# Two-branch gated attention block with residual layer norm

A Trainium2 kernel in raw Bass for eight cores, and a series of changes to it. Each change is traced through the code, then its result is given.

`Sched.op` records every instruction with the keys that it reads and writes, and `emit` replays one stream per engine, turning dependencies into waits on one counter per compute engine and on rings of DMA semaphores. Between compute instructions of one engine other than TensorE, `_need_sync` keeps the wait only up to eight positions apart. The first phase projects, normalises and rotates sixteen 128-row tiles into `QB` and `KB`; then the loop over `all_b` runs four windows of attention batches, with scores on TensorE, `exp` on ScalarE, `bias` on VectorE and sums in PSUM banks 4 and 5. In each trip `pump` issues matmuls from `fill` (queries, gates, projections and output rows). `tick` then runs deferred work such as epilogue steps, layer norm, and loads and stores of the `XB` slots.

## The inputs

The reference program's inputs, by name, type and shape, before any split over the cores:

~~~text
x: float32 [8, 2048, 1024]
w_in: float32 [1, 1024, 4608]
b_gate: float32 [1, 2048]
sink_a: float32 [1, 8]
qnorm_b: float32 [1, 64]
knorm_b: float32 [1, 64]
w_proj_a: float32 [1, 512, 1024]
w_proj_b: float32 [1, 512, 1024]
w_out: float32 [1, 1024, 1024]
ln_g: float32 [1, 1024]
ln_b: float32 [1, 1024]
~~~

## The kernel

This version passes the check below.

~~~python
import contextlib
import numpy as np
import concourse.bass as bass
import concourse.mybir as mybir
from concourse.bass_utils import run_bass_kernel_spmd
F32 = mybir.dt.float32
BF16 = mybir.dt.bfloat16
F32R = mybir.dt.float32r
AF = mybir.ActivationFunctionType
ALU = mybir.AluOpType
SEQ = 2048
DM = 1024
QK_EPS = 1e-6
LN_EPS = 1e-5
DN_ALPHA = 2.0 ** 0.25
ENGS = ("pe", "act", "dve", "pool", "sp")
DMA_POOL = {"sp": 12, "pool": 12, "act": 4}
class Op:
    __slots__ = ("idx", "eng", "fn", "dma", "deps", "signal", "cnt", "pos", "dsem", "dval")
    def __init__(self, idx, eng, fn, dma):
        self.idx = idx
        self.eng = eng
        self.fn = fn
        self.dma = dma
        self.deps = ()
        self.signal = False
        self.cnt = 0
        self.pos = 0
        self.dsem = None
        self.dval = 0
class Sched:
    def __init__(self, nc):
        self.nc = nc
        self.ops = []
        self.last_w = {}
        self.rd_eng = {}
        self.rd_dma = {}
    def op(self, eng, fn, reads=(), writes=(), dma=False):
        o = Op(len(self.ops), eng, fn, dma)
        deps = set()
        for r in reads:
            w = self.last_w.get(r)
            if w is not None:
                deps.add(w)
            if r[0] == "PS":
                deps.update(v for q, v in self.rd_eng.get(r, {}).items() if q != eng)
        for k in writes:
            w = self.last_w.get(k)
            if w is not None:
                deps.add(w)
            deps.update(self.rd_eng.get(k, {}).values())
            deps.update(self.rd_dma.get(k, ()))
        o.deps = tuple(sorted(deps))
        for r in reads:
            if dma:
                self.rd_dma.setdefault(r, []).append(o.idx)
            else:
                self.rd_eng.setdefault(r, {})[eng] = o.idx
        for k in writes:
            self.last_w[k] = o.idx
            self.rd_eng[k] = {}
            self.rd_dma[k] = []
        self.ops.append(o)
        return o
    def _need_sync(self, p, o):
        if p.eng == o.eng and not o.dma:
            if p.eng == "pe":
                return False
            if o.pos - p.pos > 8:
                return False
        return True
    def emit(self, es):
        nc = self.nc
        ops = self.ops
        streams = {e: [] for e in ENGS}
        for o in ops:
            o.pos = len(streams[o.eng])
            streams[o.eng].append(o)
        for o in ops:
            for d in o.deps:
                p = ops[d]
                if p.dma:
                    continue
                if self._need_sync(p, o):
                    p.signal = True
        for e in ENGS:
            c = 0
            for o in streams[e]:
                if o.dma:
                    continue
                if o.signal:
                    c += 1
                o.cnt = c
        esem = {e: es.enter_context(nc.semaphore(f"es_{e}")) for e in ("pe", "act", "dve", "pool")}
        dsems = {q: [es.enter_context(nc.semaphore(f"ds_{q}{i}")) for i in range(n)]
                 for q, n in DMA_POOL.items()}
        for q, n in DMA_POOL.items():
            k = 0
            for o in streams[q]:
                if o.dma:
                    o.dsem = (q, k % n)
                    o.dval = 16 * (k // n + 1)
                    k += 1
        def run_stream(e, engobj):
            waited = {}
            def wait(semkey, sem, val):
                if waited.get(semkey, 0) >= val:
                    return
                waited[semkey] = val
                engobj.wait_ge(sem, val)
            for o in streams[e]:
                for d in o.deps:
                    p = ops[d]
                    if p.dma:
                        wait(("d",) + p.dsem, dsems[p.dsem[0]][p.dsem[1]], p.dval)
                    elif self._need_sync(p, o):
                        wait(("e", p.eng), esem[p.eng], p.cnt)
                if o.dma:
                    sem = dsems[o.dsem[0]][o.dsem[1]]
                    if o.dval > 16:
                        wait(("d",) + o.dsem, sem, o.dval - 16)
                    o.fn(engobj).then_inc(sem, 16)
                else:
                    ins = o.fn(engobj)
                    if o.signal:
                        ins.then_inc(esem[e], 1)
            if e in DMA_POOL:
                last = {}
                for o in streams[e]:
                    if o.dma:
                        last[o.dsem] = o.dval
                for k, v in last.items():
                    wait(("d",) + k, dsems[k[0]][k[1]], v)
        block = es.enter_context(nc.Block())
        @block.sync
        def _(eng):
            run_stream("sp", eng)
        @block.tensor
        def _(eng):
            run_stream("pe", eng)
        @block.scalar
        def _(eng):
            run_stream("act", eng)
        @block.vector
        def _(eng):
            run_stream("dve", eng)
        @block.gpsimd
        def _(eng):
            run_stream("pool", eng)
def build_program():
    nc = bass.Bass("TRN2", target_bir_lowering=False)
    d_xT = nc.dram_tensor("xT", [4, 128, 4096], F32, kind="ExternalInput").ap()
    d_x = nc.dram_tensor("x", [SEQ, DM], F32, kind="ExternalInput").ap()
    d_ws = nc.dram_tensor("ws", [128, 8192], F32, kind="ExternalInput").ap()
    d_wg = nc.dram_tensor("wg", [7, 128, 4096], F32, kind="ExternalInput").ap()
    d_wpa = nc.dram_tensor("wpa", [128, 4096], F32, kind="ExternalInput").ap()
    d_wpb = nc.dram_tensor("wpb", [128, 4096], F32, kind="ExternalInput").ap()
    d_wo = nc.dram_tensor("wo", [128, 8192], F32, kind="ExternalInput").ap()
    d_cvec = nc.dram_tensor("cvec", [128, 20], F32, kind="ExternalInput").ap()
    d_gqk = nc.dram_tensor("gqk", [128, 128], F32, kind="ExternalInput").ap()
    d_lng = nc.dram_tensor("lng", [128, DM], F32, kind="ExternalInput").ap()
    d_lnb = nc.dram_tensor("lnb", [128, DM], F32, kind="ExternalInput").ap()
    d_cs = nc.dram_tensor("cs", [128, 1024], F32, kind="ExternalInput").ap()
    d_bias = nc.dram_tensor("biasA", [128, 8 * 384], F32, kind="ExternalInput").ap()
    d_ident = nc.dram_tensor("ident", [128, 128], F32, kind="ExternalInput").ap()
    d_out = nc.dram_tensor("out", [SEQ, DM], F32, kind="ExternalOutput").ap()
    with contextlib.ExitStack() as es:
        def sb(name, shape, dt):
            return es.enter_context(nc.sbuf_tensor(name, shape, dt))
        XT = sb("XT", [128, 4, 8, 512], BF16)
        SZR = sb("SZ", [128, 4096], F32)
        QB = sb("QB", [128, 4, 4, 512], BF16)
        KB = sb("KB", [128, SEQ], BF16)
        VX = sb("VX", [128, 16, 256], BF16)
        ONES = sb("ONES", [128, 32], BF16)
        WROT = sb("WROT", [128, 2, 8, 512], BF16)
        WR = sb("WR", [128, 8192], F32)
        PT = sb("PT", [128, 6, 2, 512], BF16)
        G = sb("G", [128, 5, 512], F32)
        O = sb("O", [128, 2, 512], F32)
        R = sb("R", [128, 2, 512], F32)
        TR = sb("TR", [128, 2, 256], F32)
        D = sb("D", [128, 2, 2, 8], F32)
        QA = sb("QA", [128, 2, 4, 512], BF16)
        KA = sb("KA", [128, SEQ], BF16)
        BIASC = sb("BIASC", [128, 8, 768], BF16)
        T = sb("T", [128, 4096], F32)
        LNG = sb("LNG", [128, DM], F32)
        LNB = sb("LNB", [128, DM], F32)
        CV = sb("CV", [128, 20], F32)
        CVH = sb("CVH", [128, 16], F32)
        ESINK = sb("ESINK", [128, 4], F32)
        IDENT = sb("IDENT", [128, 128], BF16)
        GQK = sb("GQK", [128, 128], F32)
        SS = sb("SS", [128, 2, 10], F32)
        RS = sb("RS", [128, 2, 10], F32)
        STT = sb("STT", [128, 2, 12], F32)
        MV = sb("MV", [128, 2, 2], F32)
        SM = sb("SM", [128, 2, 4], F32)
        NHALF = sb("NHALF", [128, 1], F32)
        SCR = sb("SCR", [128, 12], F32)
        PS = es.enter_context(nc.psum_tensor("PS", [128, 8, 512], F32))
        PSF = PS[:].rearrange("p b f -> p (b f)")
        WS = SZR[:].bitcast(BF16).rearrange("p (k c) -> p k c", k=8)
        SZ = SZR[:].bitcast(BF16).rearrange("p (n c t) -> p n c t", n=2, c=8)
        TAB = T[:, 0:4096].rearrange("p (a t d) -> p a t d", a=4, t=16)
        MT = T[:, 0:2048].bitcast(BF16).rearrange("p (c t) -> p c t", c=8)
        XB = [T[:, 2048 + 1024 * i:3072 + 1024 * i] for i in range(2)]
        QBF = QB[:].rearrange("p n c t -> p n (c t)").bitcast(F32)
        QAF = QA[:].rearrange("p n c t -> p n (c t)").bitcast(F32)
        XB += [QBF[:, i, :] for i in range(3)] + [QAF[:, i, :] for i in range(2)]
        WPA = WR[:, 0:2048].bitcast(BF16).rearrange("p (c o) -> p c o", c=4)
        WPB = WR[:, 2048:4096].bitcast(BF16).rearrange("p (c o) -> p c o", c=4)
        WO = WR[:, 4096:8192].bitcast(BF16).rearrange("p (c o) -> p c o", c=8)
        CS = WR[:, 0:1024].rearrange("p (a t d) -> p a t d", a=2, t=16)
        SQ = [WR[:, 1024 + 640 * i:1664 + 640 * i] for i in range(2)]
        RA = [WR[:, 2304 + 640 * i:2944 + 640 * i] for i in range(2)]
        RB = [WR[:, 3584 + 640 * i:4224 + 640 * i] for i in range(2)]
        RC = [WR[:, 4864 + 640 * i:5504 + 640 * i] for i in range(2)]
        QO = [WR[:, 6144 + 320 * i:6464 + 320 * i].bitcast(BF16) for i in range(2)]
        RG_SZ, RG_W, RG_T = ("RG", "SZ"), ("RG", "W"), ("RG", "T")
        RG_Q0, RG_Q1 = ("RG", "Q0"), ("RG", "Q1")
        RG_B = [("RG", "B", n) for n in range(4)]
        RG_B0, RG_B1, RG_B2 = RG_B[0:3]
        RG_Q = [RG_Q0, RG_Q1]
        s = Sched(nc)
        def pk(b, h=None):
            return [("PS", b, 0), ("PS", b, 1)] if h is None else [("PS", b, h)]
        def mm(out, lhsT, rhs, start, stop, reads, writes, skip=False):
            s.op("pe", lambda e: e.matmul(out, lhsT=lhsT, rhs=rhs, start=start, stop=stop, skip_group_check=skip),
                 reads=reads, writes=writes)
        def act(out, in_, func, reads, writes, bias=None, scale=None):
            kw = {}
            if bias is not None:
                kw["bias"] = bias
            if scale is not None:
                kw["scale"] = scale
            s.op("act", lambda e: e.activation(out=out, in_=in_, func=func, **kw), reads=reads, writes=writes)
        def tt(eng, out, in0, in1, op, reads, writes):
            s.op(eng, lambda e: e.tensor_tensor(out=out, in0=in0, in1=in1, op=op), reads=reads, writes=writes)
        def stt(out, in0, scalar, in1, op0, op1, reads, writes):
            s.op("dve", lambda e: e.scalar_tensor_tensor(out=out, in0=in0, scalar=scalar, in1=in1, op0=op0, op1=op1),
                 reads=reads, writes=writes)
        def dma(eng, out, in_, reads, writes):
            s.op(eng, lambda e: e.dma_start(out=out, in_=in_), reads=reads, writes=writes, dma=True)
        sw_n = [0]
        def switch(rg):
            k = sw_n[0]
            sw_n[0] += 1
            s.op("dve", lambda e: e.memset(SCR[:, k:k + 1], 0.0), writes=[rg])
        def load_ws(kc, after=()):
            dma("pool", WS[:, kc, :], d_ws[:, kc * 1024:(kc + 1) * 1024], [RG_SZ] + list(after), [("WS", kc)])
        def load_xt(n, k0, k1, after=()):
            dma("pool", XT[:, n, k0:k1, :], d_xT[n, :, k0 * 512:k1 * 512].rearrange("p (k t) -> p k t", t=512),
                list(after), [("XT", n, k) for k in range(k0, k1)])
        def wg_piece(g, slot, q):
            dma("pool", WROT[:, slot, 2 * q:2 * q + 2, :],
                d_wg[g, :, q * 1024:(q + 1) * 1024].rearrange("p (k c) -> p k c", c=512), [], [("W", slot, q)])
        bg = []
        def background(fn, tag=None):
            bg.append((tag, fn))
        slow = []
        def flush(tag):
            k = max([i for i, b_ in enumerate(bg) if b_[0] == tag], default=-1)
            for _ in range(k + 1):
                bg.pop(0)[1]()
        def load_wg(i):
            for q in range(4):
                background((lambda q: lambda: wg_piece(seq[i], i % 2, q))(q), ("WG", i))
        dma("sp", CV[:], d_cvec, [], [("CV",)])
        dma("sp", CS, d_cs.rearrange("p (a t d) -> p a t d", a=2, t=16), [RG_W], [("CS",)])
        dma("sp", GQK[:], d_gqk, [], [("GQK",)])
        load_ws(0)
        load_xt(0, 0, 2)
        load_ws(1)
        load_ws(2)
        load_xt(0, 2, 4)
        s.op("pool", lambda e: e.memset(ONES[:], 1.0), writes=[("ONES",)])
        s.op("pool", lambda e: e.memset(NHALF[:], -0.5), writes=[("NHALF",)])
        load_ws(3, [("WS", 0)])
        load_ws(4, [("WS", 0)])
        load_xt(0, 4, 6, [("WS", 1)])
        load_ws(5, [("WS", 2)])
        load_ws(6, [("XT", 0, 2)])
        load_xt(0, 6, 8, [("WS", 3)])
        load_ws(7, [("WS", 4)])
        dma("pool", IDENT[:], d_ident, [], [("IDENT",)])
        load_xt(1, 0, 4, [("WS", 5)])
        load_xt(1, 4, 8, [("WS", 6)])
        act(ESINK[:], CV[:, 16:20], AF.Exp, reads=[("CV",)], writes=[("ESINK",)])
        s.op("dve", lambda e: e.tensor_scalar_mul(out=CVH[:], in0=CV[:, 0:16], scalar1=0.5),
             reads=[("CV",)], writes=[("CVH",)])
        for qk in range(2):
            for hf in range(2):
                g_own = GQK[:, 64 * qk + 32 * hf:64 * qk + 32 * hf + 32].unsqueeze(1).to_broadcast([128, 16, 32])
                tt("dve", TAB[:, qk, :, 32 * hf:32 * hf + 32], CS[:, 0], g_own, ALU.mult,
                   [("GQK",), ("CS",), RG_T, RG_W], [("TAB", qk, hf)])
                stt(TAB[:, 2 + qk, :, 32 * hf:32 * hf + 32], CS[:, 1], 1.0 if hf == 0 else -1.0, g_own,
                    ALU.mult, ALU.mult, [("GQK",), ("CS",), RG_T, RG_W], [("TAB", 2 + qk, hf)])
        KTAB = [("TAB", a, h) for a in range(4) for h in range(2)]
        def s_part(t, kc, bk, part):
            n, tt_ = t // 4, t % 4
            xs = XT[:, n, kc, tt_ * 128:(tt_ + 1) * 128]
            rd = [("XT", n, kc), ("WS", kc), RG_SZ]
            if part == 0:
                mm(PS[:, bk, 0:512], xs, WS[:, kc, 0:512], kc == 0, kc == 7, rd, pk(bk))
            elif part == 1:
                mm(PS[:, bk + 1, 0:384], xs, WS[:, kc, 512:896], kc == 0, kc == 7, rd, pk(bk + 1))
            else:
                mm(PS[:, bk + 1, 384:512], WS[:, kc, 896:1024], xs, kc == 0, kc == 7, rd, pk(bk + 1))
        def s_mm(t, bk):
            for part in (1, 2, 0) if t > 3 else (1, 0):
                for kc in range(8):
                    s_part(t, kc, bk, part)
        def ka_first(kc):
            mm(PS[:, 4, :], WS[:, kc, 896:1024], XT[:, 0, kc, :], kc == 0, kc == 7,
               [("XT", 0, kc), ("WS", kc), RG_SZ], pk(4))
        def s_copy(t, bk):
            act(VX[:, t, :], PS[:, bk + 1, 128:384], AF.Copy, pk(bk + 1), [("V", t)])
            if t > 3:
                act(KA[:, t * 128:(t + 1) * 128], PS[:, bk + 1, 384:512], AF.Copy, pk(bk + 1), [("KA", t)])
        def s_rope(t, bk):
            i = t % 2
            pq = PSF[:, bk * 512:bk * 512 + 640]
            for qk, lo, nh in ((0, 0, 8), (1, 512, 2)):
                for a, dst, kd in ((0, RA[i], "RA"), (2, RB[i], "RB")):
                    tab = TAB[:, a + qk, t, :].unsqueeze(1).to_broadcast([128, nh, 64])
                    tt("dve", dst[:, lo:lo + nh * 64].rearrange("p (h d) -> p h d", d=64),
                       pq[:, lo:lo + nh * 64].rearrange("p (h d) -> p h d", d=64), tab, ALU.mult,
                       pk(bk + qk) + KTAB + [RG_W, RG_T], [(kd, i, qk)])
            act(SQ[i], pq, AF.Square, pk(bk) + pk(bk + 1) + [RG_W], [("SQ", i)], scale=0.125)
            ra = RA[i].rearrange("p (h s d) -> p h s d", s=2, d=32)
            rb = RB[i].rearrange("p (h s d) -> p h s d", s=2, d=32)
            rc = RC[i].rearrange("p (h s d) -> p h s d", s=2, d=32)
            for hf in range(2):
                tt("pool", rc[:, :, hf, :], ra[:, :, hf, :], rb[:, :, 1 - hf, :], ALU.add,
                   [("RA", i, 0), ("RA", i, 1), ("RB", i, 0), ("RB", i, 1), RG_W], [("RC", i, hf)])
        def s_stat(t):
            i = t % 2
            s.op("dve", lambda e: e.tensor_reduce(out=SS[:, i, :], in_=SQ[i].rearrange("p (h d) -> p h d", d=64),
                                                  axis=mybir.AxisListType.X, op=ALU.add),
                 reads=[("SQ", i), RG_W], writes=[("SS", i)])
            act(RS[:, i, :], SS[:, i, :], AF.Ln, [("SS", i)], [("RS", i)], bias=QK_EPS, scale=1.0)
            act(RS[:, i, :], RS[:, i, :], AF.Exp, [("RS", i)], [("RS", i)], scale=-0.5)
        def s_final(t):
            i = t % 2
            tt("dve", QO[i].rearrange("p (h d) -> p h d", d=64), RC[i].rearrange("p (h d) -> p h d", d=64),
               RS[:, i, :].unsqueeze(2).to_broadcast([128, 10, 64]), ALU.mult,
               [("RC", i, 0), ("RC", i, 1), ("RS", i), RG_W], [("QO", i)])
        def s_tr(t, bk):
            i = t % 2
            ptr = PSF[:, bk * 512:bk * 512 + 320].bitcast(BF16)
            for c in range(5):
                o_, i_ = ptr[:, c * 128:(c + 1) * 128], QO[i][:, c * 128:(c + 1) * 128]
                s.op("pe", (lambda o_, i_: lambda e: e.transpose(o_, i_, IDENT[:]))(o_, i_),
                     reads=[("QO", i), ("IDENT",), RG_W], writes=pk(bk))
            act(QB[:, t // 4, :, (t % 4) * 128:(t % 4 + 1) * 128], ptr[:, 0:512].rearrange("p (c t) -> p c t", c=4),
                AF.Copy, pk(bk) + [RG_B[t // 4]], [("QB", t)])
            act(KB[:, t * 128:(t + 1) * 128], ptr[:, 512:640], AF.Copy, pk(bk), [("KB", t)])
        dense_rr = [0]
        banks = [6, 7]
        def dense_bank():
            dense_rr[0] += 1
            return banks[(dense_rr[0] - 1) % len(banks)]
        fill = []
        done = set()
        final_done = set()
        cur = [None]
        def pump(n):
            k = 0
            while k < n:
                if cur[0] is None:
                    if not fill:
                        return k
                    bank = dense_bank()
                    tag, mms, fin = fill.pop(0)
                    if tag[0] == "PJ":
                        while any((4 * tag[1] + c_, tag[3]) not in final_done for c_ in range(4)):
                            tick()
                    cur[0] = [tag, mms, fin, bank, 0]
                tag, mms, fin, bank, i = cur[0]
                mms[i](bank)
                cur[0][4] += 1
                k += 1
                if cur[0][4] == len(mms):
                    cur[0] = None
                    done.add(tag)
                    if fin is not None:
                        fin(bank)
            return k
        def ensure(tags):
            while any(t_ not in done for t_ in tags):
                assert pump(1) == 1, tags
        def wx_mms(wv, wkeys, f0, n, rg):
            def one(kc):
                def go(bank):
                    mm(PS[:, bank, :], wv[:, kc, f0:f0 + 128], XT[:, n, kc, :], kc == 0, kc == 7,
                       [wkeys(kc), ("XT", n, kc)] + rg, pk(bank))
                return go
            return [one(kc) for kc in range(8)]
        def q_wrot(gi, f, n):
            mms = wx_mms(WROT[:, gi % 2], lambda kc: ("W", gi % 2, kc // 2), f * 128, n, [])
            def first(bank):
                flush(("WG", gi))
                first_mm(bank)
            first_mm = mms[0]
            mms[0] = first
            return mms
        def add_qa(slot, c, n, after=None):
            def fin(bank):
                s.op("dve", lambda e: e.tensor_copy(out=QA[:, n % 2, c, :], in_=PS[:, bank, :]),
                     reads=pk(bank) + [RG_Q[n % 2]], writes=[("QA", c, n % 2)])
                if after is not None:
                    after()
            fill.append((("QA", c, n), q_wrot(slot, c, n), fin))
        g_rr = [0]
        def next_g():
            g_rr[0] += 1
            return (g_rr[0] - 1) % 5
        def add_z(slot, m, c, n, after=None):
            ch = 4 * m + c
            def fin(bank):
                gi = next_g()
                act(G[:, gi, :], PS[:, bank, :], AF.Tanh, pk(bank), [("G", gi)], scale=0.5)
                stt(SZ[:, n % 2, ch, :], G[:, gi, :], 1.0, PS[:, bank, :], ALU.add, ALU.mult,
                    pk(bank) + [("G", gi), RG_SZ], [("SZ", ch, n % 2)])
                if after is not None:
                    after()
            fill.append((("Z", ch, n), q_wrot(slot, c, n), fin))
        def add_p3(slot, o, n, after=None):
            gs = {}
            def fin_gate(w):
                def fin(bank):
                    gs[w] = next_g()
                    act(G[:, gs[w], :], PS[:, bank, :], AF.Tanh, pk(bank) + [("CVH",)], [("G", gs[w])],
                        bias=CVH[:, 8 * w + o:8 * w + o + 1], scale=0.5)
                    if w == 1 and after is not None:
                        after()
                return fin
            def fin_proj(w):
                def fin(bank):
                    gi = gs[w]
                    stt(G[:, gi, :], G[:, gi, :], 1.0, PS[:, bank, :], ALU.add, ALU.mult, pk(bank) + [("G", gi)], [("G", gi)])
                    if w == 1:
                        tt("dve", MT[:, o, :], G[:, gs[0], :], G[:, gs[1], :], ALU.add,
                           [("G", gs[0]), ("G", gs[1]), RG_T], [("MT", o)])
                return fin
            def proj_mms(w):
                wv, kw = (WPA, "WPA") if w == 0 else (WPB, "WPB")
                def one(kc):
                    def go(bank):
                        mm(PS[:, bank, :], wv[:, kc, o * 128:(o + 1) * 128], SZ[:, n % 2, 4 * w + kc, :],
                           kc == 0, kc == 3, [(kw, kc), ("SZ", 4 * w + kc, n % 2), RG_W, RG_SZ], pk(bank))
                    return go
                return [one(kc) for kc in range(4)]
            return ([(("GT", w, o, n), q_wrot(slot, 2 * w + o % 2, n), fin_gate(w)) for w in range(2)],
                    [(("PJ", w, o, n), proj_mms(w), fin_proj(w)) for w in range(2)])
        now = [0]
        due = {}
        def later(k, fn):
            due.setdefault(now[0] + k, []).append(fn)
        def tick():
            now[0] += 1
            for fn in due.pop(now[0], []):
                fn()
            if bg:
                bg.pop(0)[1]()
            elif slow:
                slow.pop(0)()
        xb_keys = lambda i: [("XB", i, 0), ("XB", i, 1)]
        def xslot(t):
            return t % 3 if t < 9 else t - 6 if t < 12 else t - 12 if t < 15 else 6
        def xrg(t):
            return {2: RG_B0, 3: RG_B1, 4: RG_B2, 5: RG_Q0, 6: RG_Q1}.get(xslot(t), RG_T)
        x_next = {0: 3, 1: 4, 2: 5, 3: 6, 4: 7, 5: 8, 6: 12, 7: 13, 8: 14}
        def load_x(t):
            i = xslot(t)
            dma("sp", XB[i], d_x[t * 128:(t + 1) * 128, :], [xrg(t)], xb_keys(i))
        def add_wo(t):
            i, st, rg = xslot(t), t % 2, xrg(t)
            xb = XB[i]
            def mms(h):
                def one(kc):
                    def go(bank):
                        mm(PS[:, bank, :], MT[:, kc, (t % 4) * 128:(t % 4 + 1) * 128], WO[:, kc, h * 512:(h + 1) * 512],
                           kc == 0, kc == 7, [("MT", kc), ("WO", kc), RG_W, RG_T], pk(bank))
                    return go
                return [one(kc) for kc in range(8)]
            def fin(h):
                def go(bank):
                    xh = xb[:, h * 512:(h + 1) * 512]
                    stt(xh, xh, 4.0 * DN_ALPHA, PS[:, bank, :], ALU.mult, ALU.add,
                        pk(bank) + [("XB", i, h), rg], [("XB", i, h)])
                    s.op("dve", lambda e: e.bn_stats(out=STT[:, st, 6 * h:6 * h + 6], in_=xh),
                         reads=[("XB", i, h), rg], writes=[("STT", st, h)])
                    if h == 1:
                        stats()
                return go
            def stats():
                s.op("dve", lambda e: e.bn_aggr(out=MV[:, st, :], in_=STT[:, st, :]),
                     reads=[("STT", st, 0), ("STT", st, 1)], writes=[("MV", st)])
                s.op("dve", lambda e: e.tensor_scalar_add(out=SM[:, st, 0:1], in0=MV[:, st, 1:2], scalar1=16.0 * LN_EPS),
                     reads=[("MV", st)], writes=[("SM", st, 0)])
                tt("pool", SM[:, st, 1:2], SM[:, st, 0:1], NHALF[:], ALU.pow, [("SM", st, 0), ("NHALF",)], [("SM", st, 1)])
                if t in (12, 13, 15):
                    s.op("dve", lambda e: e.tensor_scalar(out=SM[:, st, 2:3], in0=MV[:, st, 0:1], scalar1=SM[:, st, 1:2],
                                                          scalar2=-1.0, op0=ALU.mult, op1=ALU.mult),
                         reads=[("MV", st), ("SM", st, 1)], writes=[("SM", st, 2)])
                if t < 12:
                    later(2, norm)
                elif t < 15:
                    later(1, norm)
                else:
                    norm()
            def part(lo, hi):
                ks = [("XB", i, h) for h in range(lo, hi)]
                return slice(512 * lo, 512 * hi), ks
            def gain(lo, hi):
                sl, ks = part(lo, hi)
                stt(xb[:, sl], xb[:, sl], MV[:, st, 0:1], LNG[:, sl], ALU.subtract, ALU.mult,
                    ks + [("MV", st), ("LNG",), rg], ks)
            def back(lo, hi):
                sl, ks = part(lo, hi)
                stt(xb[:, sl], xb[:, sl], SM[:, st, 1:2], LNB[:, sl], ALU.mult, ALU.add,
                    ks + [("SM", st, 1), ("LNB",), rg], ks)
            def scale(lo, hi):
                sl, ks = part(lo, hi)
                act(xb[:, sl], xb[:, sl], AF.Identity, ks + [("SM", st, 1), ("SM", st, 2), rg], ks,
                    bias=SM[:, st, 2:3], scale=SM[:, st, 1:2])
            def affine(eng, tab, key, op, lo, hi):
                sl, ks = part(lo, hi)
                tt(eng, xb[:, sl], xb[:, sl], tab[:, sl], op, ks + [key, rg], ks)
            def send(lo, hi):
                sl, ks = part(lo, hi)
                dma("sp", d_out[t * 128:(t + 1) * 128, sl], xb[:, sl], ks + [rg], [])
            def norm():
                if t in (12, 13):
                    scale(0, 2)
                    affine("pool", LNG, ("LNG",), ALU.mult, 0, 2)
                    later(4, shift)
                elif t < 15:
                    gain(0, 2)
                    later(1, store)
                else:
                    gain(0, 1)
                    scale(1, 2)
                    back(0, 1)
                    send(0, 1)
                    affine("dve", LNG, ("LNG",), ALU.mult, 1, 2)
                    affine("dve", LNB, ("LNB",), ALU.add, 1, 2)
                    send(1, 2)
            def shift():
                affine("dve", LNB, ("LNB",), ALU.add, 0, 2)
                send(0, 2)
            def store():
                back(0, 2)
                send(0, 2)
                if t in x_next:
                    later(6, lambda: load_x(x_next[t]))
            for h in range(2):
                fill.append((("WO", t, h), mms(h), fin(h)))
        biasv = d_bias.rearrange("p (h q) -> p h q", h=8)
        def load_bias():
            for r in range(2):
                dma("pool", BIASC[:, :, r * 384:(r + 1) * 384], biasv, [], [("BIAS", r)])
        def load_wp():
            for w_, d_, k_, n in ((WPA, d_wpa, "WPA", 4), (WPB, d_wpb, "WPB", 4), (WO, d_wo, "WO", 8)):
                for q in range(n):
                    slow.append((lambda w_, d_, k_, q: lambda: dma(
                        "pool", w_[:, q, :], d_[:, q * 1024:(q + 1) * 1024], [RG_W], [(k_, q)]))(w_, d_, k_, q))
        def s_post(p):
            if p < 16:
                s_rope(p, sbk[p])
            if 0 < p:
                s_final(p - 1)
            if p < 16:
                s_stat(p)
        seq = [0, 1, 2] + [0, 3, 4, 5, 6, 1, 2] * 2 + [3, 4, 5, 6] * 2
        seq_n = [0]
        def group():
            i = seq_n[0]
            seq_n[0] += 1
            def after():
                if i + 2 < len(seq):
                    load_wg(i + 2)
            return seq[i], i, after
        def add_qas(ns):
            g, slot, after = group()
            assert g == 0
            for n in ns:
                for c in range(4):
                    add_qa(slot, c, n, after if (n, c) == (ns[-1], 3) else None)
        def add_zs(m, ns):
            g, slot, after = group()
            assert g == 2 - m
            for n in ns:
                for c in range(4):
                    add_z(slot, m, c, n, after if (n, c) == (ns[-1], 3) else None)
        sbk = {t: 2 * ((t + 3) % 4) for t in range(16)}
        for kc in range(8):
            for t in range(3):
                s_part(t, kc, sbk[t], 1)
                s_part(t, kc, sbk[t], 0)
            ka_first(kc)
        s_copy(0, sbk[0])
        act(KA[:, 0:512], PS[:, 4, :], AF.Copy, pk(4), [("KA", t) for t in range(4)])
        s_copy(1, sbk[1])
        s_post(0)
        load_xt(2, 0, 8)
        s_copy(2, sbk[2])
        s_post(1)
        s_mm(3, sbk[3])
        s_copy(3, sbk[3])
        for t in range(4, 16):
            s_tr(t - 4, sbk[t - 4])
            s_mm(t, sbk[t])
            s_post(t - 2)
            s_copy(t, sbk[t])
            if t == 4:
                load_xt(3, 0, 8)
            if t == 7:
                load_wg(0)
                flush(("WG", 0))
            if t == 9:
                load_wg(1)
                flush(("WG", 1))
            if t == 11:
                load_bias()
        switch(RG_SZ)
        g_qa, g_zb = group(), group()
        for n in range(2):
            for c in range(4):
                add_qa(g_qa[1], c, n, g_qa[2] if (n, c) == (1, 3) else None)
            for c in range(4):
                add_z(g_zb[1], 1, c, n, g_zb[2] if (n, c) == (1, 3) else None)
        add_zs(0, [0, 1])
        XBK, YBK = 4, 5
        st_n = [0]
        it_n = [0]
        class Step:
            def __init__(self, it, kind, c, Q, idx, last):
                self.it, self.kind, self.c, self.Q, self.idx, self.last = it, kind, c, Q, idx, last
                k = st_n[0]
                st_n[0] += 1
                self.pair = 2 * (k % 2)
                self.slot = k % 6
                if kind == "B":
                    self.parts = [(idx, 0, 512)]
                else:
                    b = 4 * Q
                    ps = [[(b - 1, 0, 128), (b + 2, 128, 512)], [(b, 0, 256), (b + 3, 256, 512)],
                          [(b + 1, 0, 384), (b + 4, 384, 512)]][idx]
                    self.parts = [p_ for p_ in ps if 0 <= p_[0] < 16]
                self.lo, self.hi = self.parts[0][1], self.parts[-1][2]
            def scores(self):
                Q, c = self.Q, self.c
                for j, a, b in self.parts:
                    for h in range(2):
                        rows = slice(64 * h, 64 * h + 64)
                        js = slice(j * 128, (j + 1) * 128)
                        if self.kind == "B":
                            lh, rh = KB[rows, js], QB[rows, Q, c, a:b]
                            rd = [("KB", j), RG_B[Q]] + [("QB", t) for t in range(4 * Q, 4 * Q + 4)]
                        else:
                            lh, rh = KA[rows, js], QA[rows, Q % 2, c, a:b]
                            rd = [("KA", j), ("QA", c, Q % 2), RG_Q[Q % 2]]
                        mm(PS[:, self.pair + h, a:b], lh, rh, True, True, rd, pk(self.pair + h))
            def exp(self):
                lo, hi, p_ = self.lo, self.hi, self.pair
                pt = PT[:, self.slot, :, lo:hi]
                act(pt, PS[:, p_:p_ + 2, lo:hi], AF.Exp, pk(p_) + pk(p_ + 1), [("PT", self.slot)], scale=0.125)
            def bias(self):
                lo, hi = self.lo, self.hi
                pt = PT[:, self.slot, :, lo:hi]
                if self.kind == "A":
                    b0 = (2 - self.idx) * 128
                    tt("dve", pt, pt, BIASC[:, 2 * self.c:2 * self.c + 2, b0 + lo:b0 + hi], ALU.mult,
                       [("PT", self.slot), ("BIAS", 0), ("BIAS", 1)], [("PT", self.slot)])
            def pv(self):
                vb = 0 if self.kind == "A" else 128
                for n_, (j, a, b) in enumerate(self.parts):
                    for h in range(2):
                        rows = slice(64 * h, 64 * h + 64)
                        if self.kind == "B":
                            sta, sto = self.idx == 0, self.last
                        else:
                            sta, sto = self.idx == 0 and n_ == 0, True
                        mm(PS[rows, XBK, a:b], VX[:, j, vb + 64 * h:vb + 64 * h + 64], PT[:, self.slot, h, a:b], sta, sto,
                           [("V", j), ("PT", self.slot)], pk(XBK, h), skip=True)
            def ones(self):
                for h in range(2):
                    for f in range(2):
                        a, b = max(self.lo, 256 * f), min(self.hi, 256 * f + 256)
                        q = 2 * h + f
                        if a < b:
                            mm(PS[32 * q:32 * q + 32, YBK, a - 256 * f:b - 256 * f], ONES[:], PT[:, self.slot, h, a:b],
                               self.idx == 0, True, [("ONES",), ("PT", self.slot)], pk(YBK, h), skip=True)
        def epilogue(kind, c, Q):
            k = it_n[0] % 2
            it_n[0] += 1
            ch = (0 if kind == "A" else 4) + c
            ensure([("Z", ch, Q)])
            sz, zk = SZ[:, Q % 2, ch, :], ("SZ", ch, Q % 2)
            tt("dve", O[:, k, :], PS[:, XBK, :], sz, ALU.mult, pk(XBK) + [zk, RG_SZ], [("O", k)])
            def turn():
                s.op("dve", lambda e: e.transpose(out=TR[:, k, :], in_=PS[:, YBK, 0:256]), reads=pk(YBK), writes=[("TR", k)])
            def rec():
                d = TR[:, k, 0:256:32]
                if kind == "A":
                    s.op("dve", lambda e: e.tensor_scalar(out=d, in0=d, scalar1=ESINK[:, c:c + 1], scalar2=None, op0=ALU.add),
                         reads=[("TR", k), ("ESINK",)], writes=[("TR", k)])
                s.op("dve", lambda e: e.reciprocal(out=D[:, k, :, :], in_=d.unsqueeze(1).to_broadcast([128, 2, 8])),
                     reads=[("TR", k)], writes=[("D", k, q, f) for q in range(4) for f in range(2)])
                for q in range(4):
                    o, f = q ^ 1, 1 - q % 2
                    s.op("dve", (lambda q, f, o: lambda e: e.tensor_copy(
                        out=D[32 * q:32 * q + 32, k, f, :], in_=D[32 * o:32 * o + 32, k, f, :]))(q, f, o),
                        reads=[("D", k, o, f)], writes=[("D", k, q, f)])
                s.op("dve", lambda e: e.transpose(
                    out=R[:, k, :], in_=D[:, k, :, :].rearrange("p f c -> p (f c)").unsqueeze(2).to_broadcast([128, 16, 32])),
                    reads=[("D", k, q, f) for q in range(4) for f in range(2)], writes=[("R", k)])
            def final():
                tt("dve", sz, O[:, k, :], R[:, k, :], ALU.mult, [("O", k), ("R", k), RG_SZ], [zk])
                final_done.add((ch, Q))
            later(1, rec)
            later(2, final)
            return turn
        def make(its):
            steps = []
            for kind, c, Q in its:
                n = 16 if kind == "B" else 3
                for i in range(n):
                    steps.append(Step(None, kind, c, Q, i, i == n - 1))
            return steps
        def batches(steps):
            out, i = [], 0
            while i < len(steps):
                n = 1 if steps[i].kind == "A" else 2
                out.append(steps[i:i + n])
                i += n
            return out
        windows = [[("B", 0, 0), ("B", 1, 0), ("B", 2, 0), ("A", 0, 0), ("A", 1, 0), ("B", 3, 0), ("A", 2, 0), ("A", 3, 0)]]
        for Q in range(1, 4):
            windows.append([(kd, c, Q) for c in range(4) for kd in ("BA" if Q == 1 else "AB")])
        all_b = [(w, bt) for w, its in enumerate(windows) for bt in batches(make(its))]
        weights = [1.0 for _ in all_b]
        left_b = [sum(x for x, (w, _) in zip(weights, all_b) if w == k) for k in range(4)]
        def start_batch(bt):
            for st in bt:
                if st.kind == "A":
                    ensure([("QA", st.c, st.Q)])
            for st in bt:
                st.scores()
            for st in bt:
                st.exp()
        def p3_all(n, before=()):
            for g in range(4):
                gi, slot, after = group()
                assert gi == 3 + g
                g0, p0 = add_p3(slot, 2 * g, n)
                g1, p1 = add_p3(slot, 2 * g + 1, n, after)
                if g == 0 and before:
                    fill.extend(g0)
                    add_wo(before[0])
                    fill.extend(g1)
                    add_wo(before[1])
                    fill.extend(p0 + p1)
                else:
                    fill.extend(g0 + p0 + g1 + p1)
        def window_fill(w):
            n = w - 1
            switch(RG_B[w - 1])
            if w == 1:
                background(lambda: load_x(2))
            if w == 3:
                switch(RG_Q0)
                for t in range(9, 12):
                    background((lambda t: lambda: load_x(t))(t))
            if w < 3:
                add_qas([w + 1])
            p3_all(n, (4 * n - 2, 4 * n - 1) if n > 0 else ())
            if w < 3:
                k = len(fill)
                add_zs(1, [w + 1])
                add_zs(0, [w + 1])
                z = fill[k:]
                del fill[k:]
                fill.extend(z[0:3])
                add_wo(4 * n)
                fill.extend(z[3:6])
                add_wo(4 * n + 1)
                fill.extend(z[6:8])
            else:
                add_wo(4 * n)
                add_wo(4 * n + 1)
        def ln_loads():
            slow.append(lambda: dma("pool", LNG[:], d_lng, [], [("LNG",)]))
            slow.append(lambda: dma("pool", LNB[:], d_lnb, [], [("LNB",)]))
            for t in range(2):
                slow.append((lambda t: lambda: load_x(t))(t))
        def close_0():
            pump(8)
            whole()
            s_tr(13, dense_bank())
            s_final(14)
            s_stat(15)
        def close_1():
            whole()
            s_tr(14, dense_bank())
            s_final(15)
        def close_2():
            whole()
            s_tr(15, dense_bank())
            switch(RG_W)
            switch(RG_T)
            load_wp()
            ln_loads()
        def whole():
            while cur[0] is not None:
                pump(1)
        closing = [close_0, close_1, close_2]
        s_tr(12, sbk[12])
        s_rope(14, sbk[14])
        dense_rr[0] = 1
        pump(8)
        start_batch(all_b[0][1])
        s_final(13)
        s_stat(14)
        s_rope(15, sbk[15])
        started = 1
        carry = 0.0
        owed = []
        for i, (w, bt) in enumerate(all_b):
            if i < len(closing):
                closing[i]()
            while started < len(all_b) and sum(len(b_) for _, b_ in all_b[i + 1:started]) < 2:
                start_batch(all_b[started][1])
                started += 1
            for st in bt:
                st.pv()
            owed.extend(bt)
            if len(owed) == 4 or bt[-1].last:
                for st in owed:
                    st.ones()
                owed.clear()
            if bt[-1].last:
                turn = epilogue(bt[-1].kind, bt[-1].c, bt[-1].Q)
            for st in all_b[i + 1][1] if i + 1 < len(all_b) else ():
                st.bias()
            if bt[-1].last:
                turn()
            rem = sum(len(f[1]) for f in fill) + (len(cur[0][1]) - cur[0][4] if cur[0] is not None else 0)
            share = rem * weights[i] / left_b[w] + carry
            n_mm = int(share)
            carry = share - n_mm
            pump(n_mm)
            left_b[w] -= weights[i]
            tick()
            if i + 1 < len(all_b) and all_b[i + 1][0] != w:
                while slow:
                    slow.pop(0)()
                window_fill(w + 1)
        switch(RG_Q1)
        load_x(15)
        banks[:] = [6, 7, 0, 1, 2, 3, 4, 5]
        dense_rr[0] %= 2
        p3_all(3, (10, 11))
        for t in range(12, 16):
            add_wo(t)
        while pump(4):
            tick()
        for _ in range(14):
            tick()
        s.emit(es)
    return nc
def _pair_idx(base):
    idx = []
    for c in range(4):
        idx += list(range(base + 64 * c, base + 64 * c + 64))
        idx += list(range(base + 64 * (4 + c), base + 64 * (4 + c) + 64))
    return idx
def _cols(base, n):
    return list(range(base, base + n))
def _pack(w, cols):
    k = w.shape[0] // 128
    m = w[:, np.array(cols, dtype=np.int64)].reshape(k, 128, len(cols)).transpose(1, 0, 2)
    return np.ascontiguousarray(m.reshape(128, k * len(cols)))
def _const_tables():
    p = np.arange(128)
    tb = np.arange(16)
    freqs = 10000.0 ** (-np.arange(16, dtype=np.float64) / 16.0)
    row = 2.0 * tb[None, :] + (p // 64)[:, None]
    col = np.broadcast_to((p % 64)[:, None].astype(np.float64), (128, 16))
    ang = np.concatenate([row[:, :, None] * freqs, col[:, :, None] * freqs], axis=2)
    cs = np.stack([np.cos(ang), np.sin(ang)], axis=1)
    sk = np.arange(128)[:, None]
    qq = np.arange(384)[None, :]
    dist = np.abs(qq - 128 - sk).astype(np.float64)
    bias = np.zeros((128, 8, 384), np.float64)
    for c in range(4):
        for h2 in range(2):
            slope = 2.0 ** (-8.0 * (c + 4 * h2 + 1) / 8.0)
            bias[:, 2 * c + h2, :] = np.where(dist <= 128, np.exp(-slope * dist), 0.0)
    f32 = lambda a: np.ascontiguousarray(a, dtype=np.float32)
    return f32(cs.reshape(128, 1024)), f32(bias.reshape(128, 8 * 384)), f32(np.eye(128))
_CACHE = {}
def kernel(x, w_in, b_gate, sink_a, qnorm_b, knorm_b, w_proj_a, w_proj_b, w_out, ln_g, ln_b):
    x = np.asarray(x, dtype=np.float32)
    w = np.asarray(w_in, dtype=np.float32)[0]
    QA_, KA_, VA_, ZA_, QB_, KB_, VB_, ZB_, GA_, GB_ = 0, 512, 640, 768, 1280, 1792, 1920, 2048, 2560, 3584
    ws = _pack(w, _pair_idx(QB_) + _cols(KB_, 128) + _cols(VA_, 128) + _cols(VB_, 128) + _cols(KA_, 128))
    groups = [_pair_idx(QA_), _pair_idx(ZB_), _pair_idx(ZA_)]
    for g in range(4):
        groups.append(_cols(GA_ + 256 * g, 256) + _cols(GB_ + 256 * g, 256))
    wg = np.stack([_pack(w, g) for g in groups], axis=0)
    rows = np.array(_pair_idx(0), dtype=np.int64)
    every = _cols(0, DM)
    wpa = _pack(np.asarray(w_proj_a, np.float32)[0][rows], every)
    wpb = _pack(np.asarray(w_proj_b, np.float32)[0][rows], every)
    wo = _pack(np.asarray(w_out, np.float32)[0], every)
    cvec = np.zeros((128, 20), np.float32)
    cvec[:, 0:16] = np.asarray(b_gate, np.float32)[0].reshape(16, 128).T
    sk = np.asarray(sink_a, np.float32)[0]
    for c in range(4):
        cvec[:64, 16 + c] = sk[c]
        cvec[64:, 16 + c] = sk[4 + c]
    gqk = np.concatenate([np.asarray(qnorm_b, np.float32)[0], np.asarray(knorm_b, np.float32)[0]])
    gqk = np.ascontiguousarray(np.broadcast_to(gqk[None, :], (128, 128)))
    lng = np.ascontiguousarray(np.broadcast_to(np.asarray(ln_g, np.float32)[0][None, :], (128, DM)))
    lnb = np.ascontiguousarray(np.broadcast_to(np.asarray(ln_b, np.float32)[0][None, :], (128, DM)))
    cs, bias, ident = _const_tables()
    if "nc" not in _CACHE:
        _CACHE["nc"] = build_program()
    nc = _CACHE["nc"]
    shared = {"ws": ws, "wg": wg, "wpa": wpa, "wpb": wpb, "wo": wo, "cvec": cvec, "gqk": gqk, "lng": lng, "lnb": lnb,
              "cs": cs, "biasA": bias, "ident": ident}
    in_maps = []
    for b in range(8):
        m = dict(shared)
        m["xT"] = np.ascontiguousarray(x[b].T.reshape(8, 128, 4, 512).transpose(2, 1, 0, 3).reshape(4, 128, 4096))
        m["x"] = np.ascontiguousarray(x[b])
        in_maps.append(m)
    res = run_bass_kernel_spmd(nc, in_maps, core_ids=list(range(8)))
    return np.stack([np.asarray(r["out"], dtype=np.float32) for r in res.results], axis=0)
~~~

## The check

Each version is built for the chip and then run in the instruction-level simulator with its race detector on. The run must end, and the outputs must be finite and agree with the reference within bounds. A version can fail by a data race (a PSUM bank conflict among them), a semaphore race, a deadlock, NaN or inf, wrong values, a read of memory that it has not written, or a refusal by the build. The simulator fills memory that was never written with NaN and refuses most reads of bytes that still belong to an earlier tile.

## Change 1, to the kernel above

~~~diff
--- before.py
+++ after.py
@@ -376,7 +376,7 @@
                     tag, mms, fin = fill.pop(0)
                     if tag[0] == "PJ":
                         while any((4 * tag[1] + c_, tag[3]) not in final_done for c_ in range(4)):
-                            tick()
+                            tick(True)
                     cur[0] = [tag, mms, fin, bank, 0]
                 tag, mms, fin, bank, i = cur[0]
                 mms[i](bank)
@@ -459,10 +459,14 @@
         due = {}
         def later(k, fn):
             due.setdefault(now[0] + k, []).append(fn)
-        def tick():
+        jobs = []
+        quiet = [False]
+        def tick(force=False):
             now[0] += 1
             for fn in due.pop(now[0], []):
                 fn()
+            if jobs and (force or not quiet[0]):
+                jobs.pop(0)()
             if bg:
                 bg.pop(0)[1]()
             elif slow:
@@ -506,11 +510,11 @@
                     s.op("dve", lambda e: e.tensor_scalar(out=SM[:, st, 2:3], in0=MV[:, st, 0:1], scalar1=SM[:, st, 1:2],
                                                           scalar2=-1.0, op0=ALU.mult, op1=ALU.mult),
                          reads=[("MV", st), ("SM", st, 1)], writes=[("SM", st, 2)])
-                if t < 12:
-                    later(2, norm)
-                elif t < 15:
-                    later(1, norm)
+                if t < 15:
+                    jobs.append(norm)
                 else:
+                    while jobs:
+                        jobs.pop(0)()
                     norm()
             def part(lo, hi):
                 ks = [("XB", i, h) for h in range(lo, hi)]
@@ -540,7 +544,7 @@
                     later(4, shift)
                 elif t < 15:
                     gain(0, 2)
-                    later(1, store)
+                    jobs.append(store)
                 else:
                     gain(0, 1)
                     scale(1, 2)
@@ -637,6 +641,7 @@
         XBK, YBK = 4, 5
         st_n = [0]
         it_n = [0]
+        its_done = [0]
         class Step:
             def __init__(self, it, kind, c, Q, idx, last):
                 self.it, self.kind, self.c, self.Q, self.idx, self.last = it, kind, c, Q, idx, last
@@ -698,6 +703,8 @@
         def epilogue(kind, c, Q):
             k = it_n[0] % 2
             it_n[0] += 1
+            while it_n[0] > 2 and its_done[0] < it_n[0] - 2:
+                jobs.pop(0)()
             ch = (0 if kind == "A" else 4) + c
             ensure([("Z", ch, Q)])
             sz, zk = SZ[:, Q % 2, ch, :], ("SZ", ch, Q % 2)
@@ -716,14 +723,15 @@
                     s.op("dve", (lambda q, f, o: lambda e: e.tensor_copy(
                         out=D[32 * q:32 * q + 32, k, f, :], in_=D[32 * o:32 * o + 32, k, f, :]))(q, f, o),
                         reads=[("D", k, o, f)], writes=[("D", k, q, f)])
+            def final():
                 s.op("dve", lambda e: e.transpose(
                     out=R[:, k, :], in_=D[:, k, :, :].rearrange("p f c -> p (f c)").unsqueeze(2).to_broadcast([128, 16, 32])),
                     reads=[("D", k, q, f) for q in range(4) for f in range(2)], writes=[("R", k)])
-            def final():
                 tt("dve", sz, O[:, k, :], R[:, k, :], ALU.mult, [("O", k), ("R", k), RG_SZ], [zk])
                 final_done.add((ch, Q))
-            later(1, rec)
-            later(2, final)
+                its_done[0] += 1
+            jobs.append(rec)
+            jobs.append(final)
             return turn
         def make(its):
             steps = []
@@ -741,7 +749,8 @@
             return out
         windows = [[("B", 0, 0), ("B", 1, 0), ("B", 2, 0), ("A", 0, 0), ("A", 1, 0), ("B", 3, 0), ("A", 2, 0), ("A", 3, 0)]]
         for Q in range(1, 4):
-            windows.append([(kd, c, Q) for c in range(4) for kd in ("BA" if Q == 1 else "AB")])
+            windows.append([(kd, c, Q) for c in range(4) for kd in "AB"])
+        windows[1] = [("B", 0, 1), ("A", 0, 1), ("B", 1, 1), ("A", 1, 1), ("B", 2, 1), ("A", 2, 1), ("A", 3, 1), ("B", 3, 1)]
         all_b = [(w, bt) for w, its in enumerate(windows) for bt in batches(make(its))]
         weights = [1.0 for _ in all_b]
         left_b = [sum(x for x, (w, _) in zip(weights, all_b) if w == k) for k in range(4)]
@@ -830,6 +839,7 @@
         started = 1
         carry = 0.0
         owed = []
+        biased = set()
         for i, (w, bt) in enumerate(all_b):
             if i < len(closing):
                 closing[i]()
@@ -845,8 +855,11 @@
                 owed.clear()
             if bt[-1].last:
                 turn = epilogue(bt[-1].kind, bt[-1].c, bt[-1].Q)
-            for st in all_b[i + 1][1] if i + 1 < len(all_b) else ():
-                st.bias()
+            for k in (i + 1, i + 2):
+                if k < len(all_b) and k not in biased and (k == i + 1 or not all_b[i + 1][1][-1].last):
+                    biased.add(k)
+                    for st in all_b[k][1]:
+                        st.bias()
             if bt[-1].last:
                 turn()
             rem = sum(len(f[1]) for f in fill) + (len(cur[0][1]) - cur[0][4] if cur[0] is not None else 0)
@@ -855,11 +868,13 @@
             carry = share - n_mm
             pump(n_mm)
             left_b[w] -= weights[i]
+            quiet[0] = i + 2 < len(all_b) and all_b[i + 2][1][0].kind == "A"
             tick()
             if i + 1 < len(all_b) and all_b[i + 1][0] != w:
                 while slow:
                     slow.pop(0)()
                 window_fill(w + 1)
+        quiet[0] = False
         switch(RG_Q1)
         load_x(15)
         banks[:] = [6, 7, 0, 1, 2, 3, 4, 5]
@@ -869,7 +884,7 @@
             add_wo(t)
         while pump(4):
             tick()
-        for _ in range(14):
+        while jobs or due:
             tick()
         s.emit(es)
     return nc
~~~

The change queues epilogue and layer-norm work in `jobs`, popped one per tick and held by `quiet`, reorders `windows[1]`, and emits `bias` up to two batches ahead. Two things are to be checked: whether `bias` always follows its batch's `exp` on the same `PT` slot, and whether `norm`, `store` and the following `load_x` are emitted before later tiles need `MV`, `SM` and `XB`.

`start_batch` runs until `all_b[i + 1:started]` holds two steps. `bias` acts only on kind `"A"`, and it acts on batch `i + 2` only behind a non-last `"A"` batch of one step, so that batch is started and its `exp` precedes.

Window 2 pumps 352 matmuls in 44 trips, 8 each; 16 follow `add_wo(5)`, so its `norm` pops in trip 41. `quiet` holds trips 42, 43 and the next window's first; `store` pops in the second, ahead of tile 7's `bn_aggr`, and `load_x(8)` six ticks on. Emission order holds.

Between `gain` and `back` VectorE gets two `SZ` updates, one `O` product, three `bias`, one `TR` transpose and two `switch` memsets, so the distance is 10 and `_need_sync` drops the wait above 8. `back` waits for the pow, which followed `tensor_scalar_add`, the instruction just before `gain`. Its read of `XB[2]`, part of `QB`, is unordered behind `gain`'s write. The Trainium skill's VectorE page says one intervening instruction removes such a stale read, so only the race detector's rule is broken.

Verdict: it fails with a data race.

Result: the version failed with a data race.

~~~text
RaceCondition: Single-core race (core 0)
READ(QB) without proper synchronization with prior op WRITE(QB) which is DVE instruction #506, but this READ is only synchronized with DVE instructions through #505.
Prior Instruction I-8064 : DVE TensorScalarPtr out=[dt.float32@QB_set:[[4096, 128], [1, 1024]]] in=[dt.float32@QB_set:[[4096, 128], [1, 1024]], dt.float32@MV_set+2:[[4, 128], [1, 1]], dt.float32@LNG_set:[[1024, 128], [1, 1024]]] op0=AluOpType.subtract reverse0=False op1=AluOpType.mult reverse1=False apply_transpose=False is_tensor_scalar_addr=False is_scalar_tensor_tensor=True is_tensor_tensor_scan=False negate_second_output=False 
[cut]
~~~

## Change 2, to the kernel above

~~~diff
--- before.py
+++ after.py
@@ -66,7 +66,7 @@
         if p.eng == o.eng and not o.dma:
             if p.eng == "pe":
                 return False
-            if o.pos - p.pos > 8:
+            if o.pos - p.pos > 24:
                 return False
         return True
     def emit(self, es):
@@ -376,7 +376,7 @@
                     tag, mms, fin = fill.pop(0)
                     if tag[0] == "PJ":
                         while any((4 * tag[1] + c_, tag[3]) not in final_done for c_ in range(4)):
-                            tick()
+                            tick(True)
                     cur[0] = [tag, mms, fin, bank, 0]
                 tag, mms, fin, bank, i = cur[0]
                 mms[i](bank)
@@ -459,10 +459,14 @@
         due = {}
         def later(k, fn):
             due.setdefault(now[0] + k, []).append(fn)
-        def tick():
+        jobs = []
+        quiet = [False]
+        def tick(force=False):
             now[0] += 1
             for fn in due.pop(now[0], []):
                 fn()
+            if jobs and (force or not quiet[0]):
+                jobs.pop(0)()
             if bg:
                 bg.pop(0)[1]()
             elif slow:
@@ -506,11 +510,11 @@
                     s.op("dve", lambda e: e.tensor_scalar(out=SM[:, st, 2:3], in0=MV[:, st, 0:1], scalar1=SM[:, st, 1:2],
                                                           scalar2=-1.0, op0=ALU.mult, op1=ALU.mult),
                          reads=[("MV", st), ("SM", st, 1)], writes=[("SM", st, 2)])
-                if t < 12:
-                    later(2, norm)
-                elif t < 15:
-                    later(1, norm)
+                if t < 15:
+                    jobs.append(norm)
                 else:
+                    while jobs:
+                        jobs.pop(0)()
                     norm()
             def part(lo, hi):
                 ks = [("XB", i, h) for h in range(lo, hi)]
@@ -540,7 +544,7 @@
                     later(4, shift)
                 elif t < 15:
                     gain(0, 2)
-                    later(1, store)
+                    jobs.append(store)
                 else:
                     gain(0, 1)
                     scale(1, 2)
@@ -637,6 +641,7 @@
         XBK, YBK = 4, 5
         st_n = [0]
         it_n = [0]
+        its_done = [0]
         class Step:
             def __init__(self, it, kind, c, Q, idx, last):
                 self.it, self.kind, self.c, self.Q, self.idx, self.last = it, kind, c, Q, idx, last
@@ -698,6 +703,8 @@
         def epilogue(kind, c, Q):
             k = it_n[0] % 2
             it_n[0] += 1
+            while it_n[0] > 2 and its_done[0] < it_n[0] - 2:
+                jobs.pop(0)()
             ch = (0 if kind == "A" else 4) + c
             ensure([("Z", ch, Q)])
             sz, zk = SZ[:, Q % 2, ch, :], ("SZ", ch, Q % 2)
@@ -716,14 +723,15 @@
                     s.op("dve", (lambda q, f, o: lambda e: e.tensor_copy(
                         out=D[32 * q:32 * q + 32, k, f, :], in_=D[32 * o:32 * o + 32, k, f, :]))(q, f, o),
                         reads=[("D", k, o, f)], writes=[("D", k, q, f)])
+            def final():
                 s.op("dve", lambda e: e.transpose(
                     out=R[:, k, :], in_=D[:, k, :, :].rearrange("p f c -> p (f c)").unsqueeze(2).to_broadcast([128, 16, 32])),
                     reads=[("D", k, q, f) for q in range(4) for f in range(2)], writes=[("R", k)])
-            def final():
                 tt("dve", sz, O[:, k, :], R[:, k, :], ALU.mult, [("O", k), ("R", k), RG_SZ], [zk])
                 final_done.add((ch, Q))
-            later(1, rec)
-            later(2, final)
+                its_done[0] += 1
+            jobs.append(rec)
+            jobs.append(final)
             return turn
         def make(its):
             steps = []
@@ -855,11 +863,13 @@
             carry = share - n_mm
             pump(n_mm)
             left_b[w] -= weights[i]
+            quiet[0] = i + 2 < len(all_b) and all_b[i + 2][1][0].kind == "A"
             tick()
             if i + 1 < len(all_b) and all_b[i + 1][0] != w:
                 while slow:
                     slow.pop(0)()
                 window_fill(w + 1)
+        quiet[0] = False
         switch(RG_Q1)
         load_x(15)
         banks[:] = [6, 7, 0, 1, 2, 3, 4, 5]
@@ -869,7 +879,7 @@
             add_wo(t)
         while pump(4):
             tick()
-        for _ in range(14):
+        while jobs or due:
             tick()
         s.emit(es)
     return nc
~~~

The change queues epilogue and layer-norm work in `jobs`, popped one per tick and held by `quiet`, and widens the same-engine sync distance from 8 to 24. Two things are to be checked: whether `norm`, `store` and the following `load_x` are emitted before later tiles use `MV`, `SM` and `XB`, and whether `rec` and `final` finish before slot `k` of `O`, `TR`, `D` and `R` is rewritten.

Tiles `t` and `t + 2` share `st`. Tile 1's `norm` is queued in window 1's trip 41 behind `rec` and `final` of `("B", 3, 1)`, and `quiet` holds the queue until window 2's trip 1. `norm` pops in trip 2, four epilogue jobs follow, `store` pops in trip 7 and `load_x(4)` comes in trip 13. Window 2 pumps 8 matmuls a trip, so tile 3's `bn_aggr`, at matmul 96, comes in trip 11, and tile 4's matmuls start in trip 35.

Tile 5's `gain` pops in trip 41 and its `back` in window 3's trip 1, with nine VectorE instructions between. Distance 10 is within 24, so `_need_sync` keeps that wait. For tile 1, `rec` between them already waits for a `tensor_scalar` behind `gain`.

`epilogue` raises `it_n` and pops `jobs` until `its_done` reaches `it_n - 2`, before it writes `O[:, k, :]`. The queue is first in, first out, and an unfinished `final` is always in it, so the previous user of slot `k` has emitted both jobs.

Verdict: it passes the check.

Result: the version passed the check.

## Change 3, to the kernel above

~~~diff
--- before.py
+++ after.py
@@ -713,9 +713,10 @@
                      reads=[("TR", k)], writes=[("D", k, q, f) for q in range(4) for f in range(2)])
                 for q in range(4):
                     o, f = q ^ 1, 1 - q % 2
-                    s.op("dve", (lambda q, f, o: lambda e: e.tensor_copy(
+                    s.op("pool", (lambda q, f, o: lambda e: e.tensor_copy(
                         out=D[32 * q:32 * q + 32, k, f, :], in_=D[32 * o:32 * o + 32, k, f, :]))(q, f, o),
                         reads=[("D", k, o, f)], writes=[("D", k, q, f)])
+            def spread():
                 s.op("dve", lambda e: e.transpose(
                     out=R[:, k, :], in_=D[:, k, :, :].rearrange("p f c -> p (f c)").unsqueeze(2).to_broadcast([128, 16, 32])),
                     reads=[("D", k, q, f) for q in range(4) for f in range(2)], writes=[("R", k)])
@@ -723,7 +724,8 @@
                 tt("dve", sz, O[:, k, :], R[:, k, :], ALU.mult, [("O", k), ("R", k), RG_SZ], [zk])
                 final_done.add((ch, Q))
             later(1, rec)
-            later(2, final)
+            later(2, spread)
+            later(3, final)
             return turn
         def make(its):
             steps = []
@@ -741,7 +743,8 @@
             return out
         windows = [[("B", 0, 0), ("B", 1, 0), ("B", 2, 0), ("A", 0, 0), ("A", 1, 0), ("B", 3, 0), ("A", 2, 0), ("A", 3, 0)]]
         for Q in range(1, 4):
-            windows.append([(kd, c, Q) for c in range(4) for kd in ("BA" if Q == 1 else "AB")])
+            windows.append([(kd, c, Q) for c in range(4) for kd in "AB"])
+        windows[1] = [("B", 0, 1), ("A", 0, 1), ("B", 1, 1), ("A", 1, 1), ("B", 2, 1), ("A", 2, 1), ("A", 3, 1), ("B", 3, 1)]
         all_b = [(w, bt) for w, its in enumerate(windows) for bt in batches(make(its))]
         weights = [1.0 for _ in all_b]
         left_b = [sum(x for x, (w, _) in zip(weights, all_b) if w == k) for k in range(4)]
@@ -830,6 +833,7 @@
         started = 1
         carry = 0.0
         owed = []
+        biased = set()
         for i, (w, bt) in enumerate(all_b):
             if i < len(closing):
                 closing[i]()
@@ -845,8 +849,11 @@
                 owed.clear()
             if bt[-1].last:
                 turn = epilogue(bt[-1].kind, bt[-1].c, bt[-1].Q)
-            for st in all_b[i + 1][1] if i + 1 < len(all_b) else ():
-                st.bias()
+            for k in (i + 1, i + 2):
+                if k < len(all_b) and k not in biased and (k == i + 1 or not all_b[i + 1][1][-1].last):
+                    biased.add(k)
+                    for st in all_b[k][1]:
+                        st.bias()
             if bt[-1].last:
                 turn()
             rem = sum(len(f[1]) for f in fill) + (len(cur[0][1]) - cur[0][4] if cur[0] is not None else 0)
~~~

The change moves the `D` copies to GpSimd with a separate `spread` and later `final`, reorders `windows[1]`, and emits `bias` up to two batches ahead. Two things are to be checked: whether `bias` always follows its batch's `exp` on the same `PT` slot, and whether the GpSimd copies of `D` are ordered after the reciprocal and before the transpose in `spread`.

`bias` acts only on kind `"A"`, whose batches hold one step. `start_batch` runs until `all_b[i + 1:started]` holds two steps, and the test on `.last` lets batch `i + 2` through only behind a non-last batch, so an `"A"` batch there is already started and its `exp` precedes on the same slot.

Each copy reads a `("D", k, o, f)` key that the reciprocal wrote and waits on `esem["dve"]`; `spread` reads all eight keys and waits on `esem["pool"]`. `D` is ordered.

The copies meet the pow of the layer norm. Window 1 spreads 320 matmuls over 44 trips, and `add_wo(0)` ends at matmul 264, in trip 36. `("A", 3, 1)` now ends in trip 35, whose tick runs `rec`. Trip 36 pumps `tensor_scalar_add` and `ALU.pow` before its tick emits `spread`, so the VectorE count that the pow awaits covers none of these copies. By the Trainium skill's GpSimd page, Pool cores run on independently: core 0 reads partitions 32–47 of `D` for `q = 0` while core 2 reads them in `SM`, which the race detector counts as a race.

Verdict: it fails with a data race.

Result: the version failed with a data race.

~~~text
RaceCondition: Serialization hazard (Pool instruction with Q7 core 0 reading SBUF partitions 32-47 then Pool instruction with Q7 core 2 reading SBUF partitions 32-47): the earlier instruction is Pool instruction #172 and engine Pool is only synchronized with Pool instructions through #170 when the current instruction issues; two Q7 cores both reading, or both writing, the same 16 SBUF partitions at the same time can corrupt data and hang the Pool engine (seen on trn2 hardware). Make the Pool engine wait for the earlier instruction's completion before it issues the current one.
Earlier instruction:
I-8880 :  PL TensorCopy out=[dt.float32@D_set+8:[[32, 32], [1, 8]]] in=[dt.float32@D_set+1032:[[32, 32], [1, 8]]]  update:S[es_pool]++1
Current instruction:
[cut]
~~~
